# A change to a kernel

A Trainium2 kernel in raw Bass. Each change is traced through the code before it is run; then its result is given, and at the end why.

## The inputs

From the reference program:

~~~python
D_MODEL = 1024
BATCH = 1
SEQ = 128
DEPTH = 2
DEC_BATCH = 1
DEC_SEQ = 128
PAST_LEN = 128
GRID_W = 64
D_CONV = 512
N_HEADS = 8
HEAD_DIM = 64
V_DIM = 2 * HEAD_DIM
ATTN_W = N_HEADS * V_DIM
AXIS_DIM = HEAD_DIM // 2
ROPE_BASE = 10000.0
Q_BLOCK = 128
D_FF = 2816
N_EXPERTS = 8
TOP_K = 2
D_FF_EXPERT = 1408
N_DENSE = (DEPTH + 1) // 2
N_MOE = DEPTH // 2
ALPHA = (2 * DEPTH) ** 0.25
BETA = (8 * DEPTH) ** -0.25
LN_EPS = 1e-5
D_IN = 3 * D_CONV + 3 * ATTN_W + 2 * D_MODEL
IN_SPLITS = [D_CONV, 2 * D_CONV, 3 * D_CONV, 3 * D_CONV + ATTN_W, 3 * D_CONV + 2 * ATTN_W,
             3 * D_CONV + 3 * ATTN_W, 3 * D_CONV + 3 * ATTN_W + D_MODEL]
kernel_name = 'hybrid_diffusion_conv_diffattn_step'
_drawn_inputs = setup_inputs
def setup_inputs(seed: int = 0) -> dict:
    key = jax.random.key(seed)
    ks = iter(jax.random.split(key, 40))
    def nrm(shape, scale):
        return jax.random.normal(next(ks), shape, jnp.float32) * scale
    d = D_MODEL
    return {
        'x_prompt': nrm((BATCH, SEQ, d), 1.0),
        'x_sample': nrm((DEC_BATCH, DEC_SEQ, d), 1.0),
        'cache_k': nrm((DEC_BATCH, DEPTH, N_HEADS, PAST_LEN, V_DIM), 1.0),
        'cache_v': nrm((DEC_BATCH, DEPTH, N_HEADS, PAST_LEN, V_DIM), 1.0),
        'c': nrm((DEC_BATCH, d), 1.0),
        'c_ctx': nrm((d,), 1.0),
        'ln_in_g': 1.0 + nrm((d,), 0.02),
        'ln_in_b': nrm((d,), 0.02),
        'ada_w': nrm((DEPTH, d, 6 * d), 0.5 * d ** -0.5),
        'ada_b': nrm((DEPTH, 6 * d), 0.02),
        'w_in': nrm((DEPTH, d, D_IN), d ** -0.5),
        'conv_w': nrm((DEPTH, 3, D_CONV), 0.5),
        'conv_b': nrm((DEPTH, D_CONV), 0.02),
        'w_conv_out': nrm((DEPTH, D_CONV, d), D_CONV ** -0.5),
        'lam_q1': nrm((DEPTH, HEAD_DIM), 0.1),
        'lam_k1': nrm((DEPTH, HEAD_DIM), 0.1),
        'lam_q2': nrm((DEPTH, HEAD_DIM), 0.1),
        'lam_k2': nrm((DEPTH, HEAD_DIM), 0.1),
        'subln_g': 1.0 + nrm((DEPTH, V_DIM), 0.02),
        'w_attn_out': nrm((DEPTH, ATTN_W, d), ATTN_W ** -0.5),
        'w_out': nrm((DEPTH, d, d), BETA * d ** -0.5),
        'ln1_g': 1.0 + nrm((DEPTH, d), 0.02),
        'ln1_b': nrm((DEPTH, d), 0.02),
        'ln2_g': 1.0 + nrm((DEPTH, d), 0.02),
        'ln2_b': nrm((DEPTH, d), 0.02),
        'ffn_w_gate': nrm((N_DENSE, d, D_FF), d ** -0.5),
        'ffn_w_up': nrm((N_DENSE, d, D_FF), d ** -0.5),
        'ffn_w_down': nrm((N_DENSE, D_FF, d), BETA * D_FF ** -0.5),
        'moe_router': nrm((N_MOE, d, N_EXPERTS), d ** -0.5),
        'moe_w_gate': nrm((N_MOE, N_EXPERTS, d, D_FF_EXPERT), d ** -0.5),
        'moe_w_up': nrm((N_MOE, N_EXPERTS, d, D_FF_EXPERT), d ** -0.5),
        'moe_w_down': nrm((N_MOE, N_EXPERTS, D_FF_EXPERT, d), BETA * D_FF_EXPERT ** -0.5),
    }
def setup_inputs(seed=0):
    import zlib
    import numpy as np
    out = dict(_drawn_inputs(seed))
    spreads = {}
    factors = {'ln_in_b': 2.677,
     'conv_b': 31.312,
     'lam_q1': 7.013,
     'lam_k1': 8.0,
     'lam_q2': 6.765,
     'lam_k2': 8.0,
     'subln_g': 39.687,
     'ln_in_g': 2.774}
    for name, (base, spread) in spreads.items():
        noise = np.random.default_rng([zlib.crc32(name.encode()), seed]).standard_normal(out[name].shape)
        drawn = base * np.exp(spread * noise) if base else spread * noise
        out[name] = __import__('jax').numpy.asarray(drawn.astype(out[name].dtype))
    for name, factor in factors.items():
        out[name] = (out[name] * factor).astype(out[name].dtype)
    return out
~~~

## The kernel

This version passes the check below. Parts that the changes do not touch are left out, as marked.

~~~python
import math
from contextlib import ExitStack
import concourse.bass as bass
from concourse import mybir
F32 = mybir.dt.float32
F32R = mybir.dt.float32r
ALU = mybir.AluOpType
ACT = mybir.ActivationFunctionType
AX_X = mybir.AxisListType.X
P = 128
D = 1024
KD = D // P
T = 128
G = 2
DEPTH = 2
# ... lines 16 to 23 left out
DENSE_PARTS = 2816 // FF
COL = 512
D_IN = 6656
IN_BLOCKS = D_IN // COL
ADA_BLOCKS = 6 * D // COL
QUAD = 4
QUADS = DEPTH * ADA_BLOCKS // QUAD
WIDE = (COL, COL, FF - 2 * COL)
ALPHA = (2 * DEPTH) ** 0.25
EPS = 1e-5
SCALE = HD ** -0.5
SLOTS = 3
PARTS = 4
UNIT = 1024
DOWN = [(0, 4), (4, 8), (8, 11)]
# ... lines 39 to 45 stand in the diff
V_LN = V_CW + V_LAYER * DEPTH
N_VEC = 5 * DEPTH + 8 + 1
def program(nc, a, out):
    with ExitStack() as ctx:
        def sb(name, shape, dt=F32):
# ... lines 51 to 53 left out
        raw = sb("raw", [P, SLOTS, PARTS * UNIT])
        w_hi = sb("w_hi", [P, PARTS, UNIT], F32R)
        w_lo = sb("w_lo", [P, PARTS, UNIT], F32R)
        xT_hi = sb("xT_hi", [P, KD, G, T], F32R)
        xT_lo = sb("xT_lo", [P, KD, G, T], F32R)
# ... lines 59 to 76 left out
        st = sb("st", [P, G, 2, 6])
        mv = sb("mv", [P, G, 2])
        sd = sb("sd", [P, G + 1])
        rstd = sb("rstd", [P, G])
        nmr = sb("nmr", [P, G])
# ... lines 82 to 89 left out
        eps_c = sb("eps_c", [P, 1])
        r_raw = sb("r_raw", [P, KD, NE])
        r_hi = sb("r_hi", [P, KD, 66], F32R)
        r_lo = sb("r_lo", [P, KD, 66], F32R)
# ... lines 94 to 97 left out
        before = sb("before", [P, P])
# ... lines 99 to 109 left out
        bank = [ctx.enter_context(nc.psum_tensor(f"bank{i}", [P, COL], F32)) for i in range(8)]
# ... lines 111 to 114 left out
        xhat = flat[:, B_V * 1024:(B_V + 2) * 1024].rearrange("p (g d) -> p g d", g=G)
        modulated = flat[:, B_Q * 1024:(B_Q + 2) * 1024].rearrange("p (g k t) -> p g k t", g=G, k=KD)
        gate_bc = [[flat[:, b * 1024:(b + 1) * 1024] for b in bs] for bs in ((B_K, B_K + 1), (B_U, B_GATTN + 1))]
# ... lines 118 to 131 left out
        ln_gb = [flat[:, b * 1024:(b + 2) * 1024].rearrange("p (w d) -> p w d", w=2) for b in (B_GCONV, 0, 0, 0, 0)]
# ... lines 133 to 154 left out
        raw_in = [[sem(f"raw_in{i}_{u}") for u in range(2)] for i in range(SLOTS)]
        hi_done = sem("hi_done")
        lo_done = sem("lo_done")
# ... lines 158 to 161 left out
        ld_c, ld_cache, ld_ln = sem("ld_c"), sem("ld_cache"), sem("ld_ln")
# ... lines 163 to 168 left out
        stats_ok, std_ok, nmr_ok, xhat_ok, x_ok = (sem(n) for n in ("stats_ok", "std_ok", "nmr_ok", "xhat_ok", "x_ok"))
        group_out = sem("group_out")
        ada_cols, ada_kept, coef_ok = sem("ada_cols"), sem("ada_kept"), sem("coef_ok")
        xhat_t, mod_act, mod_dve, mod_hi, mod_ok = (sem(n) for n in ("xhat_t", "mod_act", "mod_dve", "mod_hi", "mod_ok"))
# ... lines 173 to 175 left out
        idled = sem("idled")
# ... lines 177 to 190 left out
        rows_zero, x_sent, x_in, gx_t, gx_hi, gx_ok = (sem(n) for n in ("rows_zero", "x_sent", "x_in", "gx_t", "gx_hi", "gx_ok"))
        y_ok, y_sent, y_kept, y_gated = (sem(n) for n in ("y_ok", "y_sent", "y_kept", "y_gated"))
        y_in = [[sem(f"y_in{i}_{g}") for g in range(G)] for i in range(2)]
        r_zero, r_parts, r_mm, r_row, r_col, r_max, r_exp = (
            sem(n) for n in ("r_zero", "r_parts", "r_mm", "r_row", "r_col", "r_max", "r_exp"))
        Q_LAYER = (IN_BLOCKS + 5) // SLOTS
        Q_EXPERT = PER_EXPERT // SLOTS
        turn0 = [0, Q_LAYER + DENSE_PARTS * Q_EXPERT]
# ... lines 199 to 239 left out
        def ring(q, s, half):
            if isinstance(q, int) and q * SLOTS + s < N_FIXED:
                return seat(place["weights", q * SLOTS + s, half])
            return s, half, q + (RAW0 + 1)
        FULL = (COL, 4)
        KINDS = [(n, 4) for n in WIDE for _ in range(2)] + [(COL, k1 - k0) for k0, k1 in DOWN]
        def cut(kind, unit):
            n, chunks = kind
            first = 2 if chunks > 2 else 1
            return (0, first * n) if unit % 2 == 0 else (first * n, (chunks - first) * n)
# ... lines 250 to 253 left out
        def multiplied(eng, q, s, unit=PARTS - 1):
            eng.wait_ge(parts_free, q * (PARTS * SLOTS) + (PARTS * s + unit + 1 + PARTS))
        block = ctx.enter_context(nc.Block())
        @block.sync
        def _(sp):
            def free(i):
                if i >= 2 * SLOTS:
                    kind, n, half = stream[i - 2 * SLOTS]
                    if kind == "ada":
                        sp.wait_ge(ada_sum, 2 * n + half + 1)
                    else:
                        sp.wait_ge(lo_done, PARTS * n + 2 * half + 2)
# ... lines 266 to 289 left out
            def expert(q, w, others, others_at=SLOTS):
                for j in range(PER_EXPERT):
                    if j == others_at:
                        others()
                    for half in range(2):
                        s = j % SLOTS
                        sp.wait_ge(lo_done, (q + (j // SLOTS - 1)) * (PARTS * SLOTS) + (PARTS * s + 2 * half + 2))
# ... lines 297 to 302 left out
            for i, (kind, n, half) in enumerate(stream):
                free(i)
                r, part, _ = seat(i)
# ... lines 306 to 310 left out
            def first_rows():
                sp.wait_ge(x_sent, 16 * 2 * G)
                sp.wait_ge(gx_t, 1)
                x_load(1)
            def one(p, e):
                def between():
                    y_store(p - 1, y_sent)
                    sp.wait_ge(gx_t, p + 1)
# ... lines 319 to 327 left out
            for g in range(G):
                for half in range(2):
                    sp.wait_ge(x_ok, 2 * DEPTH + 2 * g + half + 1)
                    sp.dma_start(out[g][0][:, half * COL:(half + 1) * COL], x[:, g, half * COL:(half + 1) * COL]).then_inc(stored, 16)
            sp.wait_ge(kv_kept, 64 * DEPTH)
            sp.wait_ge(stored, 16 * 2 * G)
        @block.gpsimd
        def _(pool):
            n_self = [0]
            def then(ins):
                n_self[0] += 1
                ins.then_inc(pool_s, 1)
                pool.wait_ge(pool_s, n_self[0])
# ... lines 341 to 345 left out
            pool.sem_inc(ident_ok, 1)
# ... lines 347 to 351 left out
            pool.sem_inc(const_ok, 1)
# ... lines 353 to 356 left out
            pool.dma_start(bias_rows[0:DEPTH * 6 * KD, :], a["ada_b"].rearrange("l (n p) -> (l n) p", p=P)).then_inc(ld_vec, 16)
# ... lines 358 to 363 left out
            for n, (g, b) in enumerate(((a["ln_in_g"], a["ln_in_b"]), (a["ln1_g"][0], a["ln1_b"][0]),
                                        (a["ln2_g"][0], a["ln2_b"][0]), (a["ln1_g"][1], a["ln1_b"][1]))):
                vec(V_LN + n * 16, g, KD)
                vec(V_LN + n * 16 + KD, b, KD)
# ... lines 368 to 372 left out
            then(pool.affine_select(out=before[:, :], in_=all_ones[:, :], compare_op=ALU.is_gt, fill=0.0, base=0,
                                    pattern=[[1, P]], channel_multiplier=-1))
            then(pool.memset(pad[:, :, :], 0.0))
            pool.sem_inc(const_ok, 1)
# ... lines 377 to 392 stand in the diff
                pool.dma_start(ln_gb[n][:, 0, :], g.unsqueeze(0).to_broadcast([P, D])).then_inc(ld_ln, 16)
                pool.dma_start(ln_gb[n][:, 1, :], b.unsqueeze(0).to_broadcast([P, D])).then_inc(ld_ln, 16)
# ... lines 395 to 401 stand in the diff
            for l in range(DEPTH):
                if l:
                    pool.wait_ge(j_sq, JOBS * l)
                for i, name in enumerate(("lam_q1", "lam_k1", "lam_q2", "lam_k2")):
# ... lines 406 to 411 left out
                make_x(2 * l)
# ... lines 413 to 420 left out
                pool.dma_start(gate_rows[2 * l:2 * l + 2].rearrange("n g (k d) -> k n g d", d=P),
                               ada_rows[0:KD, 0, :].rearrange("k (n g d) -> k n g d", n=2, d=P)).then_inc(gate_kept, 16)
                pool.wait_ge(gate_kept, 16 * (l + 1))
                pool.wait_ge(kv_kept, 64 * (l + 1))
                for n in (2 * l, 2 * l + 1):
                    if n % 2:
                        pool.wait_ge(merged, 2 * l + 2)
# ... lines 428 to 435 stand in the diff
                    then(pool.memset(x_slot, 0.0))
                    for i in range(PASSES + 1):
                        pool.dma_start(x_rows[i * P:(i + 1) * P, :], x_slot).then_inc(rows_zero, 16)
# ... lines 439 to 453 stand in the diff
                for i in range(2):
                    pool.indirect_dma_start(best_y[i][:, g, :], None, y_rows,
                                            bass.IndirectOffsetOnAxis(ap=row_no[:, i, g:g + 1], axis=0)).then_inc(y_in[i][g], 16)
        @block.scalar
        def _(act):
            act_n = [0]
            def then(ins):
                act_n[0] += 1
                ins.then_inc(act_s, 1)
                act.wait_ge(act_s, act_n[0])
            def hi(q, s, units=range(PARTS), kind=FULL):
                for unit in units:
                    at, n = cut(kind, unit)
                    r, half, turn = ring(q, s, unit // 2)
                    if unit % 2 == 0:
                        act.wait_ge(raw_in[r][half], turn * 16)
                    act.wait_ge(parts_free, q * (PARTS * SLOTS) + (PARTS * s + unit + 1))
                    at += half * 2 * UNIT
                    nc.scalar.activation(w_hi[:, unit, 0:n], raw[:, r, at:at + n], ACT.Copy).then_inc(hi_done, 1)
            def ln_std(n, g):
                act.wait_ge(stats_ok, G * n + g + 1)
                nc.scalar.activation(sd[:, g:g + 1], mv[:, g, 1:2], ACT.Sqrt, bias=eps_c[:, 0:1]).then_inc(std_ok, 1)
            def ln_scale(n, g):
# ... lines 477 to 513 stand in the diff
                    act.wait_ge(ada_kept, i - 1)
                nc.scalar.activation(ada_rows[:, i % 2, :], bank[ADA][:, :], ACT.Copy).then_inc(ada_out, 1)
            def gates_in_rows(l):
                act.wait_ge(gate_t, l + 1)
                nc.scalar.activation(ada_rows[0:KD, 0, :], bank[0][0:KD, :], ACT.Copy).then_inc(gate_row, 1)
            def expert(q, ec, last):
                for j in range(PER_EXPERT):
                    nq, ns, n = q + (j + 1) // SLOTS, (j + 1) % SLOTS, (KINDS + [FULL])[j + 1]
                    ahead = j < PER_EXPERT - 1 or not last
                    if ahead:
                        hi(nq, ns, (0, 1), n)
# ... lines 525 to 541 left out
            def gathered(p):
                for i in range(2):
                    act.wait_ge(gx_t, p + 1)
                    nc.scalar.activation(xT_hi[:, 4 * i:4 * i + 4, 0, :], four(bank[i]), ACT.Copy).then_inc(gx_hi, 1)
            def one_pass(q, p, last):
                for j in range(PER_EXPERT):
                    nq, ns, n = q + (j + 1) // SLOTS, (j + 1) % SLOTS, (KINDS + [FULL])[j + 1]
                    ahead = j < PER_EXPERT - 1 or not last
                    if j in (3, 5, 7):
# ... lines 551 to 553 left out
                        nc.scalar.activation(hT_hi[:, k0:k1, 0, :], bank[4 + c % 2][:, 0:(k1 - k0) * T].rearrange("p (k t) -> p k t", t=T),
                                             ACT.Copy).then_inc(hT_hi_ok, 1)
# ... lines 556 to 563 left out
                    if j == 8:
# ... lines 565 to 569 left out
                        nc.scalar.activation(y_slot[:, 0:COL], bank[6][:, :], ACT.Copy).then_inc(y_ok, 1)
# ... lines 571 to 577 left out
                    if j == 8:
                        multiplied(act, q + j // SLOTS, j % SLOTS)
                        nc.scalar.activation(y_slot[:, COL:2 * COL], bank[7][:, :], ACT.Copy).then_inc(y_ok, 1)
                    if j in (0, 2, 4):
                        c, n = j // 2, WIDE[j // 2]
                        multiplied(act, q + j // SLOTS, j % SLOTS)
                        nc.scalar.activation(h[:, 0, c * COL:c * COL + n], bank[c % 2][:, 0:n], ACT.Silu).then_inc(g_silu, 1)
            act.wait_ge(c_zero, 1)
            act.dma_start(c_rows[0:KD, :], a["c_ctx"].rearrange("(n p) -> n p", p=P)).then_inc(ld_c, 16)
            act.dma_start(c_rows[KD:2 * KD, :], a["c"][0].rearrange("(n p) -> n p", p=P)).then_inc(ld_c, 16)
            act.wait_ge(c_t, 1)
            nc.scalar.activation(cond[:, :, :], bank[7][:, 0:2 * KD].rearrange("p (g k) -> p g k", g=G), ACT.Silu).then_inc(silu_ok, 1)
            act.wait_ge(silu_ok, 1)
            act.wait_ge(cond_zero, 1)
            at = G * (QUAD - 1)
            nc.scalar.activation(cond_st[:, :, at:at + G], cond[:, :, :].rearrange("p g k -> p k g"), ACT.Copy).then_inc(silu_ok, 1)
# ... lines 594 to 598 left out
            ada_copy(0)
            for l in range(DEPTH):
                q0 = turn0[l]
                if l == 0:
# ... lines 603 to 613 stand in the diff
                    if b < B_GCONV:
                        if b == B_V:
                            act.wait_ge(x_ok, 2 * l + 1)
                        nc.scalar.activation(blk(b, 0), banks[0][:, :], ACT.Copy).then_inc(in_out0, 1)
# ... lines 618 to 620 left out
                def conv_part(c):
                    act.wait_ge(conv_f, KC * l + c + 1)
                    nc.scalar.activation(hT_hi[:, c, :, :], conv_res(c), ACT.Copy).then_inc(conv_hi, 1)
                def qk_kept(j):
# ... lines 625 to 628 left out
                    nc.scalar.activation(qkT[:, j % 2, 0:n], bank[QK][:, 0:n], ACT.Copy).then_inc(j_qkT, 1)
                def exponentials(j):
# ... lines 631 to 634 left out
                    for i in range(2):
                        ins = nc.scalar.activation(e_buf[:, j % 2, i, 0:n], scores(i)[:, 0:n], ACT.Exp,
                                                   bias=nmx[:, j % 2, i:i + 1], scale=SCALE,
# ... lines 638 to 644 left out
                def heads_std(half):
                    act.wait_ge(j_sq, JOBS * l + JOBS // 2 * (half + 1))
                    at = slice(JOBS // 2 * half, JOBS // 2 * (half + 1))
                    nc.scalar.activation(osd[:, at], osq[:, at], ACT.Sqrt, bias=eps_c[:, 0:1], scale=1.0 / VD).then_inc(osd_ok, 1)
                def heads_turned(some):
                    for i in some:
                        act.wait_ge(oT_t, 4 * l + i + 1)
                        k0 = 4 - 4 * (i // 2)
                        nc.scalar.activation(hT_hi[:, k0:k0 + 4, i % 2, :], four(bank[i]), ACT.Copy,
                                             scale=sublng[:, l:l + 1]).then_inc(oT_hi, 1)
# ... lines 655 to 659 left out
                for tick in range(1, TICKS + 1):
                    pos, unit = divmod(tick - 1, PARTS)
                    if l == 0 and tick == 2:
                        act.wait_ge(ld_small, 32)
                        act.wait_ge(r_zero, 1)
                        act.wait_ge(idled, 1)
                        nc.scalar.activation(r_hi[:, :, 0:NE], r_raw[:, :, :], ACT.Copy).then_inc(r_parts, 1)
# ... lines 667 to 707 left out
                else:
                    act.wait_ge(slot_mm, 1)
                    nc.scalar.activation(slot_no, bank[3][:, P:2 * P], ACT.Copy).then_inc(slot_ok, 1)
# ... lines 711 to 716 left out
                    act.sem_inc(y_sent, 16)
                    for i, picked in enumerate((sel_half, gx_t)):
                        act.wait_ge(picked, 1)
                        nc.scalar.activation(xT_hi[:, 4 * i:4 * i + 4, 0, :], four(bank[i]), ACT.Copy).then_inc(gx_hi, 1)
# ... lines 721 to 730 left out
        def _(dve):
            dve_n = [0]
            V = nc.vector
            def then(ins):
                dve_n[0] += 1
                ins.then_inc(dve_s, 1)
                dve.wait_ge(dve_s, dve_n[0])
            def lo(q, s, units=range(PARTS), kind=FULL):
                for unit in units:
                    at, n = cut(kind, unit)
                    r, half, _ = ring(q, s, unit // 2)
                    dve.wait_ge(hi_done, q * (PARTS * SLOTS) + (PARTS * s + unit + 1))
                    at += half * 2 * UNIT
                    V.tensor_tensor(w_lo[:, unit, 0:n], raw[:, r, at:at + n], w_hi[:, unit, 0:n].bitcast(F32),
                                    ALU.subtract).then_inc(lo_done, 1)
            def statistics(g):
                for half in range(2):
                    ins = V.bn_stats(st[:, g, half, :], x[:, g, half * COL:(half + 1) * COL])
                then(ins)
                V.bn_aggr(mv[:, g, :], st[:, g, :, :].rearrange("p a b -> p (a b)")).then_inc(stats_ok, 1)
            def scales(n, g):
                dve.wait_ge(std_ok, G * n + g + 1)
# ... lines 753 to 810 stand in the diff
                    ahead = j < PER_EXPERT - 1 or not last
                    if ahead:
                        lo(nq, ns, (0, 1), n)
                    if j in (2, 4, 6):
# ... lines 815 to 817 left out
                        for g in range(G):
                            ins = V.tensor_tensor(hT_lo[:, k0:k1, g, :],
                                                  bank[2 + g][:, 0:(k1 - k0) * T].rearrange("p (k t) -> p k t", t=T),
                                                  hT_hi[:, k0:k1, g, :].bitcast(F32), ALU.subtract)
# ... lines 822 to 832 left out
            def route():
# ... lines 834 to 851 left out
                dve.sem_inc(mask_ok, 1)
                then(V.tensor_tensor(rs[:, 2, :], rs[:, 1, :], rs[:, 0, :], ALU.subtract))
                dve.sem_inc(r_max, 1)
# ... lines 855 to 867 left out
            def places():
# ... lines 869 to 888 left out
                V.tensor_scalar(row_no[:, :, :], row_f[:, :, :], float(NE * P), None, ALU.add).then_inc(rows_ok, 1)
# ... lines 890 to 897 left out
                dve.sem_inc(plan_ok, 1)
                then(V.tensor_scalar(off[:, 0:1], plan_f[:, 0:1], -float(P), float(NE * P + 1), ALU.mult, ALU.add))
                then(V.tensor_scalar(last_rel[:, :, :], row_f[:, :, :], off[:, 0:1], None, ALU.add))
            def gathered(p):
                for i in range(2):
                    dve.wait_ge(gx_hi, p * 2 + (i + 1))
                    V.tensor_tensor(xT_lo[:, 4 * i:4 * i + 4, 0, :], four(bank[i]),
                                    xT_hi[:, 4 * i:4 * i + 4, 0, :].bitcast(F32), ALU.subtract).then_inc(gx_ok, 1)
            def back_selected():
# ... lines 907 to 912 left out
                V.tensor_tensor(last_sel, last_terms[:, 0], last_terms[:, 1], ALU.add).then_inc(back_sel, 1)
            def one_pass(q, p, last):
                for j in range(PER_EXPERT):
                    nq, ns, n = q + (j + 1) // SLOTS, (j + 1) % SLOTS, (KINDS + [FULL])[j + 1]
                    ahead = j < PER_EXPERT - 1 or not last
                    if j in (3, 5, 7):
# ... lines 919 to 921 left out
                        V.tensor_tensor(hT_lo[:, k0:k1, 0, :], bank[4 + c % 2][:, 0:(k1 - k0) * T].rearrange("p (k t) -> p k t", t=T),
                                        hT_hi[:, k0:k1, 0, :].bitcast(F32), ALU.subtract).then_inc(hT_ok, 1)
# ... lines 924 to 937 left out
            def expert_residual_norm(n):
                dve.wait_ge(gate_in[n % 2], 16 * G * (n // 2 + 1))
                dve.wait_ge(x_ok, n + 1)
                for g in range(G):
                    dve.wait_ge(y_in[1][g], 16)
                    dve.wait_ge(y_gated, g + 1)
                    V.scalar_tensor_tensor(out=best_y[0][:, g, :], in0=best_y[1][:, g, :], scalar=rs[:, 4, g:g + 1],
                                           in1=best_y[0][:, g, :], op0=ALU.mult, op1=ALU.add).then_inc(rows_summed, 1)
                for g in range(G):
                    for half in range(2):
                        dve.wait_ge(back_mm, 2 * g + half + 1)
                        at = slice(half * COL, (half + 1) * COL)
# ... lines 950 to 954 left out
                dve.wait_ge(ld_ln, 32 * (2 * DEPTH + 1))
                for g in range(G):
# ... lines 957 to 960 left out
                    for half in range(2):
                        at = slice(half * COL, (half + 1) * COL)
                        V.scalar_tensor_tensor(out=x[:, g, at], in0=x[:, g, at], scalar=rstd[:, g:g + 1], in1=ln_gb[2 * DEPTH][:, 1, at],
                                               op0=ALU.mult, op1=ALU.add).then_inc(x_ok, 1)
# ... lines 965 to 977 left out
            def rotate_sums(b):
                x1, x2, t4, _, _ = rotated(b)
# ... lines 980 to 984 left out
            V.memset(r_lo[:, :, :].bitcast(F32), 0.0).then_inc(r_zero, 1)
            def ada_keep(i, cols):
                v = 2 * (i % 3)
                bias = biasT[:, 16 * i:16 * (i + 1)].rearrange("p (b c) -> p b c", b=QUAD).unsqueeze(3).to_broadcast([P, QUAD, 4, G])
                then(V.tensor_tensor(adaT[:, i // 3, v:v + 2, :, :].rearrange("p v (h c) g -> p (v h) c g", h=2),
                                     cols.rearrange("p (c b g) -> p b c g", b=QUAD, g=G), bias, ALU.add))
                dve.sem_inc(ada_kept, 1)
# ... lines 992 to 998 left out
            def coefficients(n):
                l, i, ln = n // 2, n % 2, V_LN + n * 2 * KD
                ln_g = vecT[:, ln:ln + KD].unsqueeze(2).to_broadcast([P, KD, G])
                ln_b = vecT[:, ln + KD:ln + 2 * KD].unsqueeze(2).to_broadcast([P, KD, G])
                V.scalar_tensor_tensor(out=modA[:, n], in0=adaT[:, l, 3 * i + 1], scalar=1.0, in1=ln_g, op0=ALU.add, op1=ALU.mult)
                then(V.scalar_tensor_tensor(out=modB[:, n], in0=adaT[:, l, 3 * i + 1], scalar=1.0, in1=ln_b, op0=ALU.add,
                                            op1=ALU.mult))
                then(V.tensor_tensor(modB[:, n], modB[:, n], adaT[:, l, 3 * i], ALU.add))
                dve.sem_inc(coef_ok, 1)
            coefficients(0)
            for l in range(DEPTH):
                q0 = turn0[l]
# ... lines 1011 to 1026 stand in the diff
                    if b == B_V:
                        dve.wait_ge(x_ok, 2 * l + 1)
                    V.tensor_copy(blk(b, 1), in_banks(pos)[1][:, :]).then_inc(in_out1, 1)
                def conv(c):
                    dve.wait_ge(conv_t, KC * l + c + 1)
                    w = [vecT[:, V_CW + V_LAYER * l + 4 * i + c:V_CW + V_LAYER * l + 4 * i + c + 1] for i in range(3)]
                    bias = vecT[:, V_CB + V_LAYER * l + c:V_CB + V_LAYER * l + c + 1]
                    t = bank[ADA][:, :].rearrange("p (w g t) -> p w g t", w=2, g=G)
                    then(V.tensor_copy(pad[:, :, 1:T + 1], t[:, 1]))
                    then(V.tensor_scalar(cv[:, :, :], pad[:, :, 0:T], w[0], bias, ALU.mult, ALU.add))
# ... lines 1037 to 1050 left out
                def heads_scaled(half):
                    at = slice(JOBS // 2 * half, JOBS // 2 * (half + 1))
# ... lines 1053 to 1055 left out
                    V.tensor_tensor(o, o, ors[:, at].unsqueeze(2).to_broadcast([P, 8, VD]), ALU.mult).then_inc(on_ok, 1)
                def heads_rests(some):
                    for i in some:
                        dve.wait_ge(oT_hi, 4 * l + i + 1)
                        k0 = 4 - 4 * (i // 2)
                        at = (slice(None), slice(k0, k0 + 4), i % 2, slice(None))
                        V.scalar_tensor_tensor(out=hT_lo[at], in0=four(bank[i]), scalar=sublng[:, l:l + 1],
                                               in1=hT_hi[at].bitcast(F32), op0=ALU.mult, op1=ALU.subtract).then_inc(oT_ok, 1)
# ... lines 1064 to 1070 left out
                def difference(j):
# ... lines 1072 to 1076 left out
                    V.scalar_tensor_tensor(out=p_buf[:, y, 0:n], in0=e_buf[:, y, 1, 0:n], scalar=rsum[:, r, 1:2],
                                           in1=e_buf[:, y, 0, 0:n], op0=ALU.mult, op1=ALU.add).then_inc(j_p, 1)
# ... lines 1079 to 1084 left out
                for tick in range(1, TICKS + 1):
                    pos, unit = divmod(tick - 1, PARTS)
                    if tick == 3:
# ... lines 1088 to 1093 left out
                        for i in range(2):
                            ins = V.tensor_tensor_reduce(out=lamv[:, 2 * i, :], in0=lamv[:, 2 * i, :], in1=lamv[:, 2 * i + 1, :],
                                                         scale=1.0, scalar=0.0, op0=ALU.mult, op1=ALU.add,
# ... lines 1097 to 1120 left out
                    if unit == 3 and pos - 1 in ROTATED:
                        rotate_sums(ORDER_IN[pos - 1])
                        dve.sem_inc(roped, 1)
                    if tick == GCU_AT:
# ... lines 1125 to 1127 left out
                        dve.sem_inc(gcu_ok, 1)
# ... lines 1129 to 1154 left out
                def merged_rests(some):
                    for i in some:
                        dve.wait_ge(m_hi, 4 * l + i + 1)
                        at = (slice(None), slice(4 * (i // 2), 4 * (i // 2) + 4), i % 2, slice(None))
                        V.tensor_tensor(xT_lo[at], four(bank[i]), xT_hi[at].bitcast(F32), ALU.subtract).then_inc(m_ok, 1)
                lo(q0 + 1, 1, (0,))
                merge(0)
                lo(q0 + 1, 1, (1,))
                merged_rests((0, 1))
                lo(q0 + 1, 1, (2,))
                merge(1)
                lo(q0 + 1, 1, (3,))
                lo(q0 + 1, 2, (0, 1))
                merged_rests((2, 3))
                lo(q0 + 1, 2, (2, 3))
                q0 += 2
# ... lines 1171 to 1182 stand in the diff
                    gathered(0)
                    lo(q0, 0, (2, 3))
                    gates()
                    one_pass(q0, 0, False)
# ... lines 1187 to 1192 left out
        def _(pe):
            def mm3(o, hi, lo, wh, wl, start, stop):
                pe.matmul(o, hi, wh, start=start, stop=False)
                pe.matmul(o, lo, wh, start=False, stop=False)
                return pe.matmul(o, hi, wl, start=False, stop=stop)
            def unit_ready(q, s, unit):
# ... lines 1199 to 1208 stand in the diff
                            unit_ready(q, 0, unit)
                        for k in range(2):
                            kk = 2 * unit + k
                            ins = mm3(o, xT_hi[:, kk, g, :], xT_lo[:, kk, g, :], part(w_hi, unit, k, n),
                                      part(w_lo, unit, k, n), kk == 0, kk == KD - 1)
# ... lines 1214 to 1239 left out
            def rows_by_group(q, s, lhs_hi, lhs_lo, k0, k1):
                first = cut((1, k1 - k0), 0)[1]
                for g in range(G):
                    for unit in range(PARTS):
# ... lines 1244 to 1246 left out
                        for k in range(c0, c1):
                            ins = mm3(ACC[g][unit // 2][:, :], lhs_hi[:, k, g, :], lhs_lo[:, k, g, :],
                                      part(w_hi, unit, k - c0, COL), part(w_lo, unit, k - c0, COL), False, k == k1 - 1)
                        if g == G - 1:
                            ins.then_inc(parts_free, 1)
# ... lines 1252 to 1267 stand in the diff
                    for g in range(G):
                        ins = pe.matmul(bank[0][0:KD, (G * i + g) * P:(G * i + g + 1) * P], adaT[:, l, 2 + 3 * i, :, g], ident[:, :],
                                        start=True, stop=True)
                ins.then_inc(gate_t, 1)
            def expert(q, ec, start, last, norm):
# ... lines 1273 to 1309 left out
            def gather(p):
# ... lines 1311 to 1313 left out
                ins.then_inc(gx_t, 1)
# ... lines 1315 to 1355 left out
            pe.sem_inc(parts_free, PARTS)
# ... lines 1357 to 1360 left out
            def ada_half(h):
# ... lines 1362 to 1366 left out
                at = G * (QUAD - 1 - v)
# ... lines 1368 to 1383 left out
            for g in range(G):
                transpose_xhat(0, g)
            for n in range(6, 8):
                ada_half(n)
# ... lines 1388 to 1400 stand in the diff
                        pe.wait_ge(ada_out, quads(l)[-1] + 1)
                    else:
                        pe.wait_ge(conv_f, KC * l + c)
                    for i, b in enumerate((B_GB, B_GC)):
                        for g in range(G):
                            ins = pe.transpose(bank[ADA][:, (2 * i + g) * T:(2 * i + g + 1) * T],
                                               work[:, b, g * COL + c * P:g * COL + (c + 1) * P], ident[:, :])
# ... lines 1408 to 1514 left out
                for unit in rows(q0 + 1, 1, ACC, xT_hi, xT_lo, 0, 4, True, False):
                    if unit == 1:
                        turn_merged((2, 3))
                pe.wait_ge(m_ok, 4 * l + 4)
# ... lines 1519 to 1530 stand in the diff
                    for e in range(DENSE_PARTS):
# ... lines 1532 to 1545 stand in the diff
                        pe.matmul(bank[2][0:66, 0:G * T], r_lo[:, k, :], x_hi, start=False, stop=False)
                        ins = pe.matmul(bank[2][0:66, 0:G * T], r_hi[:, k, :], x_lo, start=False, stop=k == KD - 1)
                    ins.then_inc(r_mm, 1)
                    pe.wait_ge(r_row, 1)
# ... lines 1550 to 1571 left out
                    ins.then_inc(gx_t, 1)
# ... lines 1573 to 1614 left out
~~~

## The check

Each version is built for the chip and then run in the instruction-level simulator with its race detector on. The run must end, and the outputs must be finite and agree with the reference within bounds. A version can fail by a data race, a semaphore race, a deadlock, NaN or inf, wrong values, a read of memory that it has not written, or a refusal by the build. The simulator fills memory that was never written with NaN and refuses most reads of bytes that still belong to an earlier tile.

## Change 1, to the kernel above

~~~diff
--- before.py
+++ after.py
@@ -39,7 +39,8 @@
 CHUNKS = len(DOWN)
 PER_EXPERT = 2 * CHUNKS + len(DOWN)
 JOBS = HEADS * G
-IDLE_BEFORE, IDLE_BEHIND = 8, 16
+IDLE = 8
+BY_ACT = (4, 5, 5, 4)
 PASSES = NE + 3
 B_GB, B_GC, B_U, B_Q, B_K, B_V, B_GCONV, B_GATTN = 0, 1, 2, 3, 5, 7, 9, 11
 V_CW, V_CB, V_SG, V_LAYER = 0, 12, 16, 17
@@ -377,16 +378,6 @@
             pool.wait_ge(ada_sum, 2 * QUAD)
             pool.dma_start(rope[:, :, :], a["rope"]).then_inc(ld_small, 16)
             pool.dma_start(r_raw[:, :, :], a["moe_router"][0].rearrange("(k p) e -> p k e", p=P)).then_inc(ld_small, 16)
-            def rests(q, s, kind=FULL):
-                pool.wait_ge(lo_done, q * (PARTS * SLOTS) + PARTS * s)
-                for unit in range(PARTS):
-                    at, n = cut(kind, unit)
-                    r, half, _ = ring(q, s, unit // 2)
-                    pool.wait_ge(hi_done, q * (PARTS * SLOTS) + (PARTS * s + unit + 1))
-                    at += half * 2 * UNIT
-                    pool.tensor_tensor(w_lo[:, unit, 0:n], raw[:, r, at:at + n], w_hi[:, unit, 0:n].bitcast(F32),
-                                       ALU.subtract)\
-                        .then_inc(lo_done, 1)
             def load_ln(n):
                 g, b = [(a["ln_in_g"], a["ln_in_b"]), (a["ln1_g"][0], a["ln1_b"][0]), (a["ln2_g"][0], a["ln2_b"][0]),
                         (a["ln1_g"][1], a["ln1_b"][1]), (a["ln2_g"][1], a["ln2_b"][1])][n]
@@ -395,7 +386,7 @@
             def make_x(n):
                 pool.wait_ge(ld_ln, 32 * (n + 1))
                 for g in range(G):
-                    pool.wait_ge(xhat_ok, G * n + g + 1)
+                    pool.wait_ge(xhat_ok, 2 * (G * n + g + 1))
                     then(pool.tensor_tensor(x[:, g, :], xhat[:, g, :], ln_gb[n][:, 0, :], ALU.mult))
                     then(pool.tensor_tensor(x[:, g, :], x[:, g, :], ln_gb[n][:, 1, :], ALU.add))
                 pool.sem_inc(x_ok, 1)
@@ -428,8 +419,6 @@
                     for g in range(G):
                         pool.dma_start(gate_bc[n % 2][g], gate_rows[n, g:g + 1, :].to_broadcast([P, D])).then_inc(gate_in[n % 2], 16)
                 if l == 0:
-                    pool.wait_ge(nmr_ok, G + 1)
-                    rests(turn0[l] + Q_LAYER, 0)
                     pool.wait_ge(h_ok, 1)
                     make_x(1)
                     load_ln(2)
@@ -439,15 +428,19 @@
                     for p in range(NE - 1, PASSES):
                         pool.dma_start(y_rows[p * P:(p + 1) * P, :], x_slot).then_inc(rows_zero, 16)
                     pool.wait_ge(rows_zero, 16 * (PASSES + 1 + PASSES - (NE - 1)))
-                    pool.wait_ge(nmr_ok, G * 2 + 1)
-                    rests(turn0[1], 0)
             pool.wait_ge(rows_ok, 1)
             for g in range(G):
                 pool.wait_ge(xt_ok, 2 * g + 2)
                 for i in range(2):
                     pool.indirect_dma_start(x_rows, bass.IndirectOffsetOnAxis(ap=row_no[:, i, g:g + 1], axis=0),
                                             tokens[:, g, :], None).then_inc(x_sent, 16)
-            make_x(3)
+            pool.wait_ge(ld_ln, 32 * 2 * DEPTH)
+            for i in range(2 * G):
+                pool.wait_ge(gx_t, i + 2)
+                g = i // 2
+                then(pool.tensor_tensor(x[:, g, :], x[:, g, :] if i % 2 else xhat[:, g, :], ln_gb[3][:, i % 2, :],
+                                        ALU.add if i % 2 else ALU.mult))
+            pool.sem_inc(x_ok, 1)
             load_ln(4)
             pool.wait_ge(y_kept, 16)
             for g in range(G):
@@ -477,37 +470,47 @@
                 act.wait_ge(nmr_ok, G * n + g + 1)
                 if n % 2 == 1:
                     act.wait_ge(kv_kept, 64 * (n // 2 + 1))
-                nc.scalar.activation(xhat[:, g, :], x[:, g, :], ACT.Identity, bias=nmr[:, g:g + 1], scale=rstd[:, g:g + 1])\
-                    .then_inc(xhat_ok, 1)
+                for half in range(2):
+                    at = slice(half * COL, (half + 1) * COL)
+                    nc.scalar.activation(xhat[:, g, at], x[:, g, at], ACT.Identity, bias=nmr[:, g:g + 1], scale=rstd[:, g:g + 1])\
+                        .then_inc(xhat_ok, 1)
             def modulate(n, g):
-                act.wait_ge(xhat_t, G * n + g + 1)
-                for k in range(4):
-                    ins = nc.scalar.activation(modulated[:, g, k, :], bank[4 * g][:, k * T:(k + 1) * T], ACT.Identity,
+                for k in range(BY_ACT[n]):
+                    if k % 4 == 0:
+                        act.wait_ge(xhat_t, 2 * (G * n + g) + k // 4 + 1)
+                    ins = nc.scalar.activation(modulated[:, g, k, :], bank[4 * g + k // 4][:, k % 4 * T:(k % 4 + 1) * T], ACT.Identity,
                                                bias=modB[:, n, k, g:g + 1], scale=modA[:, n, k, g:g + 1])
-                ins.then_inc(mod_act, 1)
-            def modulated_hi(n, g):
-                act.wait_ge(mod_act, G * n + g + 1)
-                act.wait_ge(mod_dve, G * n + g + 1)
-                nc.scalar.activation(xT_hi[:, :, g, :], modulated[:, g, :, :], ACT.Copy).then_inc(mod_hi, 1)
+                    if k >= 3:
+                        ins.then_inc(mod_act, 1)
+            def modulated_hi(n, g, half):
+                begun = sum(BY_ACT[i // G] - 3 for i in range(G * n + g))
+                act.wait_ge(mod_act, begun + (BY_ACT[n] - 3 if half else 1))
+                if half:
+                    act.wait_ge(mod_dve, G * n + g + 1)
+                at = slice(4 * half, 4 * half + 4)
+                nc.scalar.activation(xT_hi[:, at, g, :], modulated[:, g, at, :], ACT.Copy).then_inc(mod_hi, 1)
             def to_next(n, q):
-                hi(q, 0, (0, 1))
+                if n % 2:
+                    nc.scalar.activation(sd[:, G:G + 1], eps_c[:, 0:1], ACT.Sqrt)
+                hi(q, 0, (0,))
                 ln_std(n, 0)
                 ln_scale(n, 0)
-                if n < 2 * DEPTH - 1:
-                    hi(q, 0, (2,))
                 act.wait_ge(coef_ok, n + 1)
                 modulate(n, 0)
                 if n < 2 * DEPTH - 1:
-                    modulated_hi(n, 0)
-                    hi(q, 0, (3,))
+                    for half in range(2):
+                        modulated_hi(n, 0, half)
+                    hi(q, 0, (1, 2, 3))
                 ln_std(n, 1)
                 ln_scale(n, 1)
                 if n == 2 * DEPTH - 1:
-                    modulated_hi(n, 0)
+                    for half in range(2):
+                        modulated_hi(n, 0, half)
                 modulate(n, 1)
-                modulated_hi(n, 1)
+                for half in range(2):
+                    modulated_hi(n, 1, half)
                 if n == 2 * DEPTH - 1:
-                    hi(q, 0, (2, 3))
+                    hi(q, 0, (1, 2, 3))
             def ada_copy(i):
                 act.wait_ge(ada_sum, 2 * QUAD * (i + 1))
                 if i >= 2:
@@ -603,11 +606,13 @@
                     hi(0, 0, (0,))
                     act.wait_ge(coef_ok, 1)
                     modulate(0, 0)
-                    modulated_hi(0, 0)
+                    for half in range(2):
+                        modulated_hi(0, 0, half)
                     hi(0, 0, (1, 2))
                     modulate(0, 1)
                     hi(0, 0, (3,))
-                    modulated_hi(0, 1)
+                    for half in range(2):
+                        modulated_hi(0, 1, half)
                 def evacuated(pos):
                     b, banks = ORDER_IN[pos], in_banks(pos)
                     multiplied(act, *slot(l, pos))
@@ -753,58 +758,73 @@
                 then(V.reciprocal(rstd[:, g:g + 1], sd[:, g:g + 1]))
                 V.scalar_tensor_tensor(out=nmr[:, g:g + 1], in0=mv[:, g, 0:1], scalar=-1.0, in1=rstd[:, g:g + 1],
                                        op0=ALU.mult, op1=ALU.mult).then_inc(nmr_ok, 1)
-            def rests_by_pool(q, s):
-                dve.wait_ge(lo_done, q * (PARTS * SLOTS) + (PARTS * s + PARTS))
             def layer_norm(n):
                 for g in range(G):
                     statistics(g)
                 for g in range(G):
                     scales(n, g)
             def modulate(n, g):
-                dve.wait_ge(xhat_t, G * n + g + 1)
-                for k in range(4, KD):
+                dve.wait_ge(xhat_t, 2 * (G * n + g + 1))
+                for k in range(BY_ACT[n], KD):
                     ins = V.tensor_scalar(modulated[:, g, k, :], bank[4 * g + 1][:, (k - 4) * T:(k - 3) * T],
                                           modA[:, n, k, g:g + 1], modB[:, n, k, g:g + 1], ALU.mult, ALU.add)
                 ins.then_inc(mod_dve, 1)
-            def modulated_rests(n, g):
-                dve.wait_ge(mod_hi, G * n + g + 1)
-                V.tensor_tensor(xT_lo[:, :, g, :], modulated[:, g, :, :], xT_hi[:, :, g, :].bitcast(F32), ALU.subtract)\
+            def modulated_rests(n, g, half):
+                dve.wait_ge(mod_hi, 2 * (G * n + g) + half + 1)
+                at = slice(4 * half, 4 * half + 4)
+                V.tensor_tensor(xT_lo[:, at, g, :], modulated[:, g, at, :], xT_hi[:, at, g, :].bitcast(F32), ALU.subtract)\
                     .then_inc(mod_ok, 1)
             def residual_norm(n, q):
                 dve.wait_ge(gate_in[n % 2], 16 * G * (n // 2 + 1))
+                dve.wait_ge(x_ok, n + 1)
                 def gated(g, half):
                     bc = gate_bc[n % 2][g][:, half * COL:(half + 1) * COL]
-                    return V.tensor_tensor(bc, bank[4 + 2 * g + half][:, :], bc, ALU.mult)
-                def add(g):
-                    then(V.scalar_tensor_tensor(out=x[:, g, :], in0=x[:, g, :], scalar=ALPHA, in1=gate_bc[n % 2][g],
+                    then(V.tensor_tensor(bc, bank[4 + 2 * g + half][:, :], bc, ALU.mult))
+                def added(g, half):
+                    at = slice(half * COL, (half + 1) * COL)
+                    then(V.scalar_tensor_tensor(out=x[:, g, at], in0=x[:, g, at], scalar=ALPHA, in1=gate_bc[n % 2][g][:, at],
                                                 op0=ALU.mult, op1=ALU.add))
-                dve.wait_ge(group_out, 2 * n + 1)
-                gated(0, 0)
-                dve.wait_ge(group_out, 2 * n + 2)
-                then(gated(0, 1))
-                dve.wait_ge(x_ok, n + 1)
-                add(0)
-                statistics(0)
+                def half_statistics(g, half):
+                    then(V.bn_stats(st[:, g, half, :], x[:, g, half * COL:(half + 1) * COL]))
+                    if half:
+                        V.bn_aggr(mv[:, g, :], st[:, g, :, :].rearrange("p a b -> p (a b)")).then_inc(stats_ok, 1)
+                for half in range(2):
+                    dve.wait_ge(group_out, 2 * n + half + 1)
+                    gated(0, half)
+                    added(0, half)
+                    half_statistics(0, half)
+                scales(n + 1, 0)
+                if n < 2 * DEPTH - 2:
+                    lo(q + 1, 0, (0,))
                 multiplied(dve, q, 2, 1)
                 gated(1, 0)
-                scales(n + 1, 0)
-                multiplied(dve, q, 2)
-                then(gated(1, 1))
-                add(1)
+                added(1, 0)
+                half_statistics(1, 0)
                 if n < 2 * DEPTH - 2:
                     modulate(n + 1, 0)
-                    modulated_rests(n + 1, 0)
-                    statistics(1)
+                    multiplied(dve, q, 2)
+                    gated(1, 1)
+                    modulated_rests(n + 1, 0, 0)
+                    added(1, 1)
+                    modulated_rests(n + 1, 0, 1)
+                    half_statistics(1, 1)
+                    lo(q + 1, 0, (1,))
                     scales(n + 1, 1)
+                    lo(q + 1, 0, (2,))
                     modulate(n + 1, 1)
+                    lo(q + 1, 0, (3,))
                 else:
-                    statistics(1)
+                    multiplied(dve, q, 2)
+                    gated(1, 1)
+                    added(1, 1)
+                    half_statistics(1, 1)
+                    scales(n + 1, 1)
                     modulate(n + 1, 0)
-                    scales(n + 1, 1)
-                    lo(q + 1, 0, (0, 1))
+                    for half in range(2):
+                        modulated_rests(n + 1, 0, half)
                     modulate(n + 1, 1)
-                    modulated_rests(n + 1, 0)
-                modulated_rests(n + 1, 1)
+                for half in range(2):
+                    modulated_rests(n + 1, 1, half)
             def expert(q, ec, last):
                 for j in range(PER_EXPERT):
                     nq, ns, n = q + (j + 1) // SLOTS, (j + 1) % SLOTS, (KINDS + [FULL])[j + 1]
@@ -1011,16 +1031,16 @@
                 if l == 0:
                     modulate(0, 0)
                     lo(0, 0, (0,))
-                    modulated_rests(0, 0)
+                    for half in range(2):
+                        modulated_rests(0, 0, half)
                     lo(0, 0, (1, 2))
                     modulate(0, 1)
                     lo(0, 0, (3,))
-                    modulated_rests(0, 1)
+                    for half in range(2):
+                        modulated_rests(0, 1, half)
                     for i in range(DEPTH):
                         then(V.tensor_scalar(sublng[:, i:i + 1], vecT[:, V_SG + V_LAYER * i:V_SG + V_LAYER * i + 1],
                                              1.0 - lam_init(i), None, ALU.mult))
-                if l:
-                    rests_by_pool(q0, 0)
                 def evacuated(pos):
                     b = ORDER_IN[pos]
                     multiplied(dve, *slot(l, pos))
@@ -1171,12 +1191,11 @@
                 residual_norm(2 * l, q0 - 1)
                 if l == 0:
                     for e in range(DENSE_PARTS):
-                        if e == 0:
-                            rests_by_pool(q0, 0)
                         expert(q0 + e * Q_EXPERT, e, e + 1 == DENSE_PARTS)
                     residual_norm(1, q0 + DENSE_PARTS * Q_EXPERT - 1)
                 else:
                     V.memset(wide[:, :, :], 0.0)
+                    lo(q0, 0, (0, 1))
                     route()
                     first_tokens()
                     places()
@@ -1199,10 +1218,18 @@
                 pe.wait_ge(lo_done, q * (PARTS * SLOTS) + (PARTS * s + unit + 1))
             def part(w, unit, k, n):
                 return w[:, unit, k * n:(k + 1) * n]
+            idle_hi, idle_lo = (w[:, :, :].rearrange("p k e -> p (k e)") for w in (r_hi, r_lo))
+            def idle_products(n, b=2):
+                for i in range(n):
+                    ins = pe.matmul(bank[b][:, :], idle_lo[:, 0:P], idle_hi[:, 0:COL], start=i == 0, stop=i == n - 1)
+                return ins
             def first_block(q, outs, n, norm):
                 for g, o in enumerate(outs):
-                    pe.wait_ge(mod_ok, G * norm + g + 1)
                     for unit in range(PARTS):
+                        if unit % 2 == 0:
+                            pe.wait_ge(mod_ok, 2 * (G * norm + g) + unit // 2 + 1)
+                        if norm and g == 0 and unit == 1:
+                            idle_products(IDLE)
                         if norm and g == 0 and unit == 2:
                             transpose_xhat(norm, 1)
                         if g == 0:
@@ -1252,16 +1279,13 @@
                         elif unit % 2 == 1:
                             ins.then_inc(group_out, 1)
             def transpose_xhat(n, g):
-                pe.wait_ge(xhat_ok, G * n + g + 1)
                 for k in range(KD):
+                    if k % 4 == 0:
+                        pe.wait_ge(xhat_ok, 2 * (G * n + g) + k // 4 + 1)
                     ins = pe.transpose(bank[4 * g + k // 4][:, (k % 4) * T:(k % 4 + 1) * T],
                                        xhat[:, g, k * P:(k + 1) * P], ident[:, :])
-                ins.then_inc(xhat_t, 1)
-            idle_hi, idle_lo = (w[:, :, :].rearrange("p k e -> p (k e)") for w in (r_hi, r_lo))
-            def idle_products(n, b=2):
-                for i in range(n):
-                    ins = pe.matmul(bank[b][:, :], idle_lo[:, 0:P], idle_hi[:, 0:COL], start=i == 0, stop=i == n - 1)
-                return ins
+                    if k % 4 == 3:
+                        ins.then_inc(xhat_t, 1)
             def gates_turned(l):
                 pe.wait_ge(ada_kept, (4, 6)[l])
                 for i in range(2):
@@ -1388,13 +1412,12 @@
             pe.wait_ge(r_zero, 1)
             idle_products(3, 7)
             ada_turn(0, bank[2][:, 0:4 * G * QUAD])
-            idle_products(IDLE_BEHIND, 7).then_inc(idled, 1)
+            idle_products(16, 7).then_inc(idled, 1)
             for l in range(DEPTH):
                 q0 = turn0[l]
                 if l:
-                    idle_products(IDLE_BEFORE)
                     transpose_xhat(2 * l, 0)
-                    idle_products(IDLE_BEHIND)
+                    idle_products(IDLE)
                 def conv_transposes(c):
                     if c == 0:
                         pe.wait_ge(gcu_ok, l + 1)
@@ -1519,12 +1542,11 @@
                 rows_by_group(q0 + 1, 2, xT_hi, xT_lo, 4, 8)
                 q0 += 2
                 pe.wait_ge(r_parts, 2)
-                idle_products(IDLE_BEFORE)
                 transpose_xhat(2 * l + 1, 0)
                 if l:
                     pe.matmul(bank[3][:, P:2 * P], all_ones[:, :], before[:, :], start=True, stop=False)
                     pe.matmul(bank[3][:, P:2 * P], all_ones[:, :], ident[:, :], start=False, stop=True).then_inc(slot_mm, 1)
-                idle_products(IDLE_BEHIND)
+                idle_products(IDLE)
                 if l:
                     transpose_xhat(2 * l + 1, 1)
                 if l == 0:
@@ -1532,14 +1554,14 @@
                         expert(q0 + e * Q_EXPERT, e, e == 0, e == DENSE_PARTS - 1, None if e else 1)
                 else:
                     def tokens_turned(g, banks):
-                        pe.wait_ge(mod_hi, G * 3 + g + 1)
+                        pe.wait_ge(mod_hi, 2 * (G * 3 + g + 1))
                         for k in range(KD):
                             ins = pe.transpose(banks[k // 4][:, (k % 4) * T:(k % 4 + 1) * T], modulated[:, g, k, :], ident[:, :])
                             if k % 4 == 3:
                                 ins.then_inc(xt_t, 1)
                     tokens_turned(0, bank[6:8])
-                    idle_products(IDLE_BEFORE)
-                    pe.wait_ge(mod_ok, G * 4)
+                    idle_products(IDLE)
+                    pe.wait_ge(mod_ok, 2 * G * 4)
                     for k in range(KD):
                         x_hi, x_lo = (w[:, k, :, :].rearrange("p g t -> p (g t)") for w in (xT_hi, xT_lo))
                         pe.matmul(bank[2][0:66, 0:G * T], r_hi[:, k, :], x_hi, start=k == 0, stop=False)
~~~

### Trace

1. Hunks in order.
- Constants: `IDLE = 8`, `BY_ACT = (4, 5, 5, 4)`.
- Pool: `rests` and its calls removed (`w_lo`, `lo_done`). `make_x` waits on a doubled `xhat_ok`. `make_x(3)` is inlined with `gx_t` waits.
- ACT: `ln_scale` writes `xhat` in halves. `modulate` reads `bank[4*g + k//4]`. `modulated_hi` goes by halves. `to_next` is reordered and gains a Sqrt into `sd[:, G]`.
- DVE: `modulate` starts at `BY_ACT[n]`. `residual_norm` goes by halves and issues `lo(q+1, 0, ...)`. `rests_by_pool` removed. `lo(q0, 0, (0, 1))` moves to the MoE branch.
- PE: `first_block` waits on `mod_ok` per half and adds `idle_products` into `bank[2]`. `transpose_xhat` waits and increments per half. Idle runs change. `mod_hi` and `mod_ok` thresholds are doubled.

2. Counts. `xhat_ok`, `xhat_t`, `mod_hi` and `mod_ok` each gain 2 per (n, g).
- PE waits `xhat_ok` at 2(2n+g) + 1, then + 2. `make_x` waits 2(2n+g+1).
- `tokens_turned` waits 14 and 16. The router waits `mod_ok` 16, the total for n = 0..3.
- `mod_act` gains 1 per call for n = 0, 3 and 2 per call for n = 1, 2. `begun` over the eight calls is 0, 1, 2, 4, 6, 8, 10, 11.
- For (1,0), half 0 waits 3 (after k=3) and half 1 waits 4 (after k=4). For (3,1) both wait 12, the total.
- `lo_done` now has DVE as its only producer: units 0, 1, 2, 3 in order for n = 0, 1, and (0,1) then (2,3) for the MoE.
- `group_out`: `elif unit % 2 == 1` gives two increments per call, matching waits 2n+1 and 2n+2.

The thresholds agree.

3. Do ACT and DVE now share a PSUM bank? Take norm 1, g = 0, with `BY_ACT[1] = 5`.
- ACT at k=4 waits `xhat_t >= 2*2 + 1 + 1 = 6` and reads `bank[1][:, 0:128]`.
- DVE `modulate(1, 0)` waits `xhat_t >= 2*(2+0+1) = 6` and reads `bank[4*g + 1]` = `bank[1]` for k = 5, 6, 7, columns 128:512.
- Before the change ACT read only `bank[4*g]` and DVE only `bank[4*g+1]`.
- Both reads span all 128 partitions, so they share every quadrant.

4. Does anything order these reads?
- DVE's waits ahead of `modulate(1, 0)` are `std_ok`, `hi_done` for unit 0, `multiplied(dve, q, 2, 1)` and `xhat_t`. ACT issues `ln_std(1, 0)` and `hi(q, 0, (0,))` before its `modulate`, so none of these covers k=4. DVE never waits on `mod_act`.
- ACT's only wait on `mod_dve` is in `modulated_hi(n, g, 1)`, which comes after k=4.
- In time, ACT runs k = 0..3 from `xhat_t >= 5` and then k=4, while DVE reaches its three reads after `half_statistics(1, 0)`. The windows can overlap.
- The same pair recurs on `bank[5]` for g = 1, and again for n = 2. For n = 0 and n = 3 the banks stay apart.
- The Trainium skill, "PSUM — Partial Sum Buffer", states that any two engines on one bank and quadrant raise a collision error. It includes a ScalarE read against a VectorE read, also at disjoint columns, and says colliding readers mostly get wrong data.

This is an unordered bank conflict. The Trainium skill does not say whether the detector reports two reads of disjoint columns.

5. The PE's first-half transpose now starts earlier, at `xhat_ok >= 2(2n+g)+1`. Is the bank free?
- g = 0 writes `bank[0]`, then `bank[1]`, while ACT writes the second half of `xhat` in SBUF, at columns disjoint from those read.
- ACT reads `bank[0]` for k = 0..3 while the PE writes `bank[1]`, a different bank.
- g = 1 writes `bank[4]` and `bank[5]`. DVE's `gated(0, half)` read those, each followed by the wait in `then`, before `stats_ok` for group 0. That precedes `xhat_ok` through `std_ok` and `nmr_ok`.

The chain closes it.

6. `idle_products(IDLE)` inside `first_block` writes `bank[2]` at g = 0, unit 1. If `outs[0]` were `bank[2]`, its `start=True` would wreck the sum. The callers that set `outs` are left out. The operands `r_hi` and `r_lo` are written before `pe.wait_ge(r_parts, 2)`, which precedes norm 1.

7. Is there a wait cycle for n+1 = 1?
- ACT `hi(q,0,(0,))` needs `parts_free` for unit 0 of the last block, and `ln_std(1,0)` is queued behind it.
- The PE gives that increment in group 1 of `rows_by_group`, with no dependence on DVE's `scales`.
- DVE then runs `scales`, `lo(0)`, `gated(1,0)`, `modulate`, the rests and `half_statistics(1,1)`, which releases ACT's `ln_std(1,1)`.
- `lo(1)` needs `hi(q,0,(1,2,3))`, issued before `ln_std(1,1)`.
- The PE's `transpose_xhat(1,1)` at unit 2 needs `xhat_ok` 7, which follows `scales(1,1)`. DVE issues that right after `lo(1)`.
- `unit_ready` for unit 2 needs `lo(2)`, issued before `modulate(1,1)`.

No cycle appears. For n = 3, ACT's `hi(q,0,(1,2,3))` follows `modulated_hi(3,1,·)`, and DVE's `lo(q0,0,(0,1))` follows all rests, so that order is consistent too.

8. `w_lo` overwrite. `lo` waits on `hi_done`, and `hi` waits on `parts_free` for that unit, so the PE has finished with both `w_hi` and `w_lo`. The removed `nmr_ok` and `lo_done` waits guarded only Pool's writes.

9. Same-engine order on DVE. `gated`, `added` and `bn_stats` each go through `then`. `bn_aggr` of group 1 is followed by `lo(1)` and by `scales`, which waits on `std_ok` and so on `stats_ok`. The earlier `dve.wait_ge(x_ok, n + 1)` covers the first write to `x`.

10. The new Sqrt writes `sd[:, 2:3]` from `eps_c`, and `sd` has `G + 1` columns. It carries no increment and runs at n = 1 and n = 3. Later ACT increments lie between the two writes, and ACT waits on its own `mod_act`. Other writers of that column, if any, are left out.

11. Inlined `make_x(3)`.
- It waits `ld_ln >= 128`, as before, but drops the `xhat_ok` wait. The preceding `xt_ok >= 4` follows `mod_hi` 16, which follows `xhat_ok` 16 and ACT's reads of `x`.
- It waits `gx_t` at 2, 3, 4, 5. By `act.wait_ge(gx_t, p + 1)` these belong to passes 1 to 4. Whether every run makes five gathers, and whether the passes reuse the bytes of `xhat` or `ln_gb[3]`, rests on lines left out.
- The gathers' printed dependencies (`x_sent`) are issued before these waits.

12. Weighing. Counts and wait chains close. The riskiest unresolved points outside step 4 are the delayed read of `xhat` in step 11 and `bank[2]` in step 6, both undecided by the printed lines. The one fault the printed code establishes is ACT's k=4 read of `bank[1]` against DVE's reads of the same bank at norm 1. It lacks an ordering on every schedule and is met before any MoE code. The forecast is a PSUM bank conflict reported as a data race. A pass remains possible if reads of disjoint columns go unreported.

Verdict before the run: it fails with a data race (chance of passing: 40 in 100).

### Result

The version failed with a data race.

~~~text
PsumBankConflict: PSUM bank conflict (core 0): DVE READ(bank1) and the earlier Activation READ(bank1) both use PSUM bank 1, partitions 0-31, and nothing orders them: the earlier instruction is Activation instruction #206 and engine DVE is only synchronized with Activation instructions through #201.
Prior Instruction I-1459 : ACT Activation wait:S[xhat_t]>=6 out=[dt.float32@work_set+3584:[[13312, 128], [1, 128]]] in=[dt.float32@bank1_set:[[512, 128], [1, 128]], dt.float32@modB_set+24:[[64, 128], [1, 1]], dt.float32@modA_set+24:[[64, 128], [1, 1]], 0] func=ActivationFunctionType.Identity  update:S[mod_act]++1
Current Instruction I-3440 : DVE TensorScalarPtr wait:S[xhat_t]>=6 out=[dt.float32@work_set+3712:[[13312, 128], [1, 128]]] in=[dt.float32@bank1_set+128:[[512, 128], [1, 128]], dt.float32@modA_set+26:[[64, 128], [1, 1]], dt.float32@modB_set+26:[[64, 128], [1, 1]]] op0=AluOpType.mult reverse0=False op1=AluOpType.add reverse1=False apply_transpose=False is_tensor_scalar_addr=False is_scalar_tensor_tensor=False is_tensor_tensor_scan=False negate_second_output=False 
~~~

## Trying a fix

Steps 3 and 4 found this fault. Activation #206 (I-1459) is `modulate(1, 0)` at k=4 and DVE I-3440 is k=5; both wait only for `xhat_t` 6 and read bank 1. DVE, synchronized through #201, needs a wait on `mod_act`, also for g = 1 and n = 2.

~~~diff
--- before.py
+++ after.py
@@ -766,4 +766,6 @@
             def modulate(n, g):
                 dve.wait_ge(xhat_t, 2 * (G * n + g + 1))
+                if BY_ACT[n] > 4:
+                    dve.wait_ge(mod_act, sum(BY_ACT[i // G] - 3 for i in range(G * n + g + 1)))
                 for k in range(BY_ACT[n], KD):
                     ins = V.tensor_scalar(modulated[:, g, k, :], bank[4 * g + 1][:, (k - 4) * T:(k - 3) * T],
~~~

The new waits are for 4, 6, 8 and 10, each reached by the k=4 activation of the same call, so the shared bank is read in turn. ACT's k=4 needs nothing that DVE issues after the wait, so no cycle should arise. What may still fail is what the conflict hid: the delayed reads of `xhat` by Pool, or the idle products in bank 2, both resting on left-out lines. A pass is likelier. Chance of passing: 77 in 100.

The patched version passed the check.

The run confirms that the added `mod_act` waits let the version pass; it was not run on a chip. The patch cures the fault and keeps `BY_ACT`. For n = 1 and 2 it gives up the overlap of DVE's three reads with ACT's five, since ACT takes k = 0 to 3 first. Another place would be ACT's k=4, with a wait on `mod_dve` before it; that was not run.

## Why change 1 failed

The rule is in the Trainium skill, "PSUM — Partial Sum Buffer": two engines on one bank and 32-partition quadrant collide, read against read and at disjoint columns included. In the earlier passing kernel the split of the banks kept the engines apart: ACT read `bank[4 * g]`, DVE `bank[4 * g + 1]`.

On a chip the harm comes when the reads overlap: by that page, status 1004 and mostly wrong data read.

The trace in hindsight. Steps 3 and 4 decided it, and they hold. Step 4's list of DVE's waits is not complete: `gate_in`, `x_ok`, `group_out` and DVE's own `dve_s` stand ahead of `modulate(1, 0)` too, and none of them covers k=4 either. Step 4's doubt is settled: the checker does report two reads at disjoint columns. The failing run stopped at the first pair; the repeats that step 4 names (`bank[5]`, n = 2) get the same kind of wait in the patched version, which passed. Steps 6, 10 and 11 rested on left-out lines. The patched version keeps the idle products into `bank[2]`, the extra Sqrt and the inlined `make_x(3)`, so the simulator's check accepts those; this settles nothing about the chip.

To carry over. When a change moves the split of PSUM evacuation between ScalarE and VectorE, list the bank each engine reads at each index. If any two of TensorE, ScalarE and VectorE access one bank and quadrant, semaphore waits must order the accesses, directly or through a chain, even two reads of disjoint columns.
